# A change to a kernel

A Trainium2 kernel in Tile. Each change is traced through the code before it is run; then its result is given, and at the end why.

## The inputs

From the reference program:

~~~python
D_MODEL = 1024
BATCH = 1
SEQ = 2048
DEPTH = 1
N_META = 16
D_SSD = D_MODEL
SSD_HEAD_DIM = 64
SSD_HEADS = D_SSD // SSD_HEAD_DIM
SSD_GROUPS = 4
SSD_STATE = 128
SSD_CONV_K = 4
SSD_CHUNK = 128
SSD_CONV_DIM = D_SSD + 2 * SSD_GROUPS * SSD_STATE
GLA_HEADS = 4
GLA_DK = D_MODEL // 2
GLA_DV = D_MODEL
GLA_HEAD_K = GLA_DK // GLA_HEADS
GLA_HEAD_V = GLA_DV // GLA_HEADS
GLA_GATE_RANK = 16
GLA_GATE_TEMP = 16.0
GLA_CHUNK = 64
N_BRANCH = 2
D_BRANCH = D_MODEL
IN_WIDTHS = (
    D_SSD,
    SSD_CONV_DIM,
    SSD_HEADS,
    GLA_DK,
    GLA_DK,
    GLA_DV,
    GLA_DV,
    GLA_GATE_RANK,
    N_BRANCH * D_MODEL,
)
N_IN = sum(IN_WIDTHS)
EPS = 1e-6
kernel_name = "hybrid_ssd_gla_gated_merge"
_drawn_inputs = setup_inputs
def setup_inputs(seed: int = 0) -> dict:
    key = jax.random.key(seed)
    ks = jax.random.split(key, 16)
    f32 = jnp.float32
    nrm = jax.random.normal
    x = nrm(ks[0], (BATCH, SEQ, D_MODEL), f32)
    meta_tokens = nrm(ks[1], (N_META, D_MODEL), f32)
    norm_w = 1.0 + 0.02 * nrm(ks[2], (DEPTH, D_MODEL), f32)
    w_in = nrm(ks[3], (DEPTH, D_MODEL, N_IN), f32) * D_MODEL ** -0.5
    conv_w = nrm(ks[4], (DEPTH, SSD_CONV_K, SSD_CONV_DIM), f32) * SSD_CONV_K ** -0.5
    conv_b = 0.02 * nrm(ks[5], (DEPTH, SSD_CONV_DIM), f32)
    dt_init = jnp.exp(jax.random.uniform(ks[6], (DEPTH, SSD_HEADS), f32,
                                         minval=math.log(1e-3), maxval=math.log(1e-1)))
    dt_bias = dt_init + jnp.log(-jnp.expm1(-dt_init))
    a_log = jnp.log(jax.random.uniform(ks[7], (DEPTH, SSD_HEADS), f32, minval=1.0, maxval=16.0))
    d_skip = 1.0 + 0.1 * nrm(ks[8], (DEPTH, SSD_HEADS), f32)
    ssd_norm_w = 1.0 + 0.02 * nrm(ks[9], (DEPTH, D_SSD), f32)
    gla_gate_w2 = nrm(ks[10], (DEPTH, GLA_GATE_RANK, GLA_DK), f32) * GLA_GATE_RANK ** -0.5
    gla_gate_b = 0.5 * nrm(ks[11], (DEPTH, GLA_DK), f32)
    gla_norm_w = 1.0 + 0.02 * nrm(ks[12], (DEPTH, GLA_HEAD_V), f32)
    w_branch = nrm(ks[13], (DEPTH, N_BRANCH, D_BRANCH, D_MODEL), f32) * D_BRANCH ** -0.5
    w_out = nrm(ks[14], (DEPTH, D_MODEL, D_MODEL), f32) * D_MODEL ** -0.5
    final_norm_w = 1.0 + 0.02 * nrm(ks[15], (D_MODEL,), f32)
    return {"x": x, "meta_tokens": meta_tokens, "norm_w": norm_w, "w_in": w_in,
            "conv_w": conv_w, "conv_b": conv_b, "dt_bias": dt_bias, "a_log": a_log,
            "d_skip": d_skip, "ssd_norm_w": ssd_norm_w, "gla_gate_w2": gla_gate_w2,
            "gla_gate_b": gla_gate_b, "gla_norm_w": gla_norm_w, "w_branch": w_branch,
            "w_out": w_out, "final_norm_w": final_norm_w}
def setup_inputs(seed=0):
    import zlib
    import numpy as np
    out = dict(_drawn_inputs(seed))
    spreads = {}
    factors = {'norm_w': 3.013,
     'conv_b': 19.448,
     'ssd_norm_w': 200.0,
     'gla_norm_w': 106.192,
     'final_norm_w': 23.433,
     'd_skip': 62.073}
    for name, (base, spread) in spreads.items():
        noise = np.random.default_rng([zlib.crc32(name.encode()), seed]).standard_normal(out[name].shape)
        drawn = base * np.exp(spread * noise) if base else spread * noise
        out[name] = __import__('jax').numpy.asarray(drawn.astype(out[name].dtype))
    for name, factor in factors.items():
        out[name] = (out[name] * factor).astype(out[name].dtype)
    return out
~~~

## The kernel

This version passes the check below. Parts that the changes do not touch are left out, as marked.

~~~python
from contextlib import ExitStack
import concourse.bass as bass
import concourse.tile as tile
from concourse import mybir
from concourse._compat import with_exitstack
F32 = mybir.dt.float32
F32R = mybir.dt.float32r
BF16 = mybir.dt.bfloat16
U8 = mybir.dt.uint8
AF = mybir.ActivationFunctionType
ALU = mybir.AluOpType
P = 128
D = 1024
KT = 8
META = 16
BLK = 512
NCH = BLK // P
SG = 4
GH = 4
NH = 16
EPS = 1e-6
NWR = 3
NSQ = 5
NT4 = 5
NACT = 8
NC1 = 8
NAS = 6
LATE_G = 2
LEVELS = (64, 32, 16, 8, 4, 2)
NMSK = len(LEVELS) + 1
QSCALE = 128.0 ** -0.5
ITEMP = 1.0 / 16.0
T_SSD = 0
T_GLA = 16
T_GATE = 32
@with_exitstack
def trunk_kernel(ctx: ExitStack, tc: tile.TileContext, xm, xmt, w_feat, w_tok, w_zm, w_br, w_o,
                 cf32, cmsk, pvec, fnw, hvec, gw2, out):
    nc = tc.nc
    seq = xm.shape[0] - META
    nblk = seq // BLK
    cnt = [0]
    def mk(pool, shape, dt, tag, **kw):
        cnt[0] += 1
        return pool.tile(shape, dt, tag=tag, name=f"{tag}_{cnt[0]}", **kw)
    base = ctx.enter_context(tc.tile_pool(name="base", bufs=1))
    wdram = ctx.enter_context(tc.tile_pool(name="wdram", bufs=1, space=bass.MemoryType.DRAM))
    dpool = ctx.enter_context(tc.tile_pool(name="dpool", bufs=2, space=bass.MemoryType.DRAM))
    mhalf = base.tile([P, 4], F32, name="mhalf")
    nc.vector.memset(mhalf, -0.5)
    def left(name):
        return wdram.tile([P, BLK], F32, tag=name, name=name, bufs=1)
    u_left = [[left(f"u_{b}_{kt}") for kt in range(KT)] for b in range(nblk)]
    y_left = [[[left(f"y{n}_{b}_{kt}") for kt in range(KT)] for b in range(nblk)] for n in range(2)]
    HB = BLK // 2
    UNIT = 2 * BLK
    nsb = seq // UNIT
    def make_sums(pool, tag, nb, braw, sums, j, c, store):
        cs = slice(c * HB, (c + 1) * HB)
        pair = [mk(pool, [P, 512], F32, tag, bufs=nb).rearrange("p (i c) -> p i c", i=2) for _ in range(2)]
        for r, (k, t) in zip((t[:, i] for t in pair for i in range(2)), ((0, 1), (0, 0), (1, 1), (1, 0))):
            nc.sync.dma_start(r, braw(4 * k + j, t)[:, cs])
        yield
        (b12, b11), (b22, b21) = [(t[:, 0], t[:, 1]) for t in pair]
        for o, x, y in ((b11, b12, b11), (b12, b22, b12), (b22, b22, b11), (b21, b21, b22)):
            nc.gpsimd.tensor_tensor(o, x, y, op=ALU.subtract)
        yield
        for dst, src in zip(sums, pair):
            store.dma_start(dst[j][:, :, cs], src)
    def new_sums(name):
        return [[wdram.tile([P, 2, BLK], F32, tag=f"{name}_t{i}_{j}", name=f"{name}_t{i}_{j}", bufs=1)
                 for j in range(4)] for i in range(2)]
    def braw_u(s):
        return lambda k, t: u_left[2 * s + t][k]
    def braw_y(n, s):
        return lambda k, t: y_left[n][2 * s + t][k]
    def braw_o(k, t):
        return w_o[t, :, k * BLK:(k + 1) * BLK]
# ... lines 79 to 82 left out
    late = []
# ... lines 84 to 91 left out
    ueven = ctx.enter_context(tc.tile_pool(name="ueven", bufs=KT))
    inputs = ctx.enter_context(ExitStack())
    spool = inputs.enter_context(tc.tile_pool(name="spool", bufs=2))
    uodd = inputs.enter_context(tc.tile_pool(name="uodd", bufs=KT))
    wpool = inputs.enter_context(tc.tile_pool(name="wpool", bufs=3))
    first = ctx.enter_context(ExitStack())
    def pool1(name, bufs):
        return first.enter_context(tc.tile_pool(name=name, bufs=bufs, side="right"))
    bpool, wk, sm, const = pool1("bpool", 1), pool1("wk", 2), pool1("sm", 4), pool1("const", 1)
    pj = ctx.enter_context(tc.tile_pool(name="pj", bufs=3, space=bass.MemoryType.PSUM))
    pt = ctx.enter_context(tc.tile_pool(name="pt", bufs=3, space=bass.MemoryType.PSUM))
    pc = ctx.enter_context(tc.tile_pool(name="pc", bufs=2, space=bass.MemoryType.PSUM))
    def bank(pool, tag):
        return mk(pool, [P, 512], F32, tag)
    cst = const.tile([P, 4, P], F32, name="cst")
# ... lines 107 to 109 left out
    pv = const.tile([P, 118], F32, name="pv")
# ... lines 111 to 117 left out
    ones_r = const.tile([P, P], F32R, name="ones_r")
# ... lines 119 to 122 left out
    s_ssd = const.tile([P, SG, 256], F32, name="s_ssd")
    s_gla = const.tile([P, GH, 256], F32, name="s_gla")
    tails = const.tile([P, 16, 3], F32, name="tails")
    nc.vector.memset(tails, 0.0)
    kept, unsaved = {}, []
    def load_w(key, src):
# ... lines 129 to 132 left out
        else:
# ... lines 134 to 137 left out
            kept[key] = wdram.tile([P, 2, n], F32, tag="k_" + key, name="k_" + key, bufs=1)
# ... lines 139 to 141 left out
    def load_raw(src):
        raw = mk(wpool, [P, 512], F32, "wr", bufs=NWR)[:, :src.shape[-1]]
        nc.sync.dma_start(raw, src)
        return raw
    def save(n):
        while len(unsaved) > n:
            nc.sync.dma_start(*unsaved.pop(0))
    def accum(ps, stat, mov, first, last, **kw):
        (sh, sl), (mh, ml) = stat, mov
        nc.tensor.matmul(ps, sh, mh, start=first, stop=False, **kw)
        nc.tensor.matmul(ps, sh, ml, start=False, stop=False, **kw)
        nc.tensor.matmul(ps, sl, mh, start=False, stop=last, **kw)
    def proj_feat(key, src, segs, moving):
        pss = [bank(pj, "pj") for _ in segs]
        for half in range(2):
            h, lo = load_w(f"{key}_{half}", src[:, half * 512:(half + 1) * 512])
            for k4 in range(4):
                kt = half * 4 + k4
                cs = slice(k4 * P, (k4 + 1) * P)
                for ps, (a, n) in zip(pss, segs):
                    accum(ps[:, :n], (h[:, cs], lo[:, cs]), moving(kt, a, n), kt == 0, kt == KT - 1)
        return pss
    def proj_tok(key, src, u, starts, banks, width=256, per=2, sub=None):
        nq = KT // per
        opened = set()
# ... lines 167 to 179 left out
    def halves_of(pool, tag):
        bks = [bank(pool, tag) for _ in range(2)]
        return bks, [(i // 2, bks[i // 2][:, i % 2 * 256:(i % 2 + 1) * 256]) for i in range(4)]
    def rstd_of(ssq, n, scale):
        r = mk(sm, [P, 4], F32, "rstd")
        nc.vector.tensor_scalar(r[:, :n], ssq, scale, EPS, op0=ALU.mult, op1=ALU.add)
        nc.gpsimd.tensor_tensor(r[:, :n], r[:, :n], mhalf[:, :n], op=ALU.pow)
        return r
    def split(h, lo, src):
        nc.scalar.activation(h, src, AF.Copy)
        nc.vector.tensor_tensor(lo, src, h.bitcast(F32), op=ALU.subtract)
    def u_tile(b):
        return mk(uodd, [P, 2, BLK], F32R, "uo") if b % 2 else mk(ueven, [P, 2, META + BLK], F32R, "ue")
    def load_u(b):
# ... lines 194 to 196 left out
        u = []
        def rows_load(r0, n, i=None):
            xt = mk(wk, [P, D], F32, "tok4", bufs=NT4) if i is None else mk(spool, [P, META + BLK], F32, "acc")[:, :BLK]
            nc.sync.dma_start(xt[:n], xm[r0:r0 + n, :] if i is None else xm[r0:r0 + n, i * BLK:(i + 1) * BLK])
            return xt
        def rstd_rows(ss, n):
            r = mk(sm, [P, 1], F32, "rs1")
            nc.vector.tensor_scalar(r[:n], ss[:n], 1.0 / D, EPS, op0=ALU.mult, op1=ALU.add)
            nc.gpsimd.tensor_tensor(r[:n], r[:n], mhalf[:n, 0:1], op=ALU.pow)
            return r
        def rows_rstd(r0, n, vector):
            ss = mk(sm, [P, 1], F32, "ss")
            xt = rows_load(r0, n)
            if vector:
                nc.vector.scalar_tensor_tensor(xt[:n], xt[:n], 1.0, xt[:n], op0=ALU.mult, op1=ALU.mult,
                                               accum_out=ss[:n])
            else:
                nc.scalar.activation(xt[:n], xt[:n], AF.Square, accum_out=ss[:n])
            return rstd_rows(ss, n)
# ... lines 216 to 265 left out
    def fetch_u(b):
        next_u[b] = yield from load_u(b)
# ... lines 268 to 270 left out
    hv = const.tile([P, 2, NH], F32, name="hv")
    nc.sync.dma_start(hv, hvec)
    hcw = const.tile([P, 16, 4], F32, name="hcw")
    nc.vector.tensor_scalar(hcw, conv_w, 0.5, None, op0=ALU.mult)
    hcb = const.tile([P, 16], F32, name="hcb")
    nc.vector.tensor_scalar(hcb, conv_b, 0.5, None, op0=ALU.mult)
    hsw = const.tile([P, 8], F32, name="hsw")
    nc.vector.tensor_scalar(hsw, ssd_w, 0.5, None, op0=ALU.mult)
    hgw = const.tile([P, 2], F32, name="hgw")
    nc.vector.tensor_scalar(hgw, gla_w, 0.5, None, op0=ALU.mult)
    nega = const.tile([P, NH], F32, name="nega")
    nc.scalar.activation(nega, hv[:, 1], AF.Exp)
    nc.vector.tensor_scalar(nega, nega, -1.0, None, op0=ALU.mult)
    w2 = const.tile([48, 512], F32R, name="w2")
    msk = const.tile([P, NMSK, P], U8, name="msk")
    def late_constants():
        w2r = mk(wk, [P, META + BLK], F32, "act", bufs=NACT)[:48, :512]
        for i in range(3):
            nc.sync.dma_start(w2r[16 * i:16 * i + 16, :], gw2)
        nc.scalar.activation(w2, w2r, AF.Copy)
        nc.vector.tensor_tensor(w2[32:48], w2r[32:48], w2[32:48].bitcast(F32), op=ALU.subtract)
        mstg = mk(wk, [P, D], F32, "tok4", bufs=NT4)[:, :NMSK * P]
        nc.sync.dma_start(mstg, cmsk)
        nc.vector.tensor_copy(msk.rearrange("p l t -> p (l t)"), mstg)
# ... lines 295 to 317 left out
        def t80(tag):
            return mk(sm, [P, 5, NH], F32, tag, bufs=1)[:, :nck]
# ... lines 320 to 327 left out
        nc.scalar.activation(e, e, AF.Exp, scale=-1.0)
# ... lines 329 to 338 left out
        ps = bank(pt, "pt")
        nc.tensor.matmul(ps[:, :nck * NH], tri, x.rearrange("p c h -> p (c h)"), start=True, stop=True)
        nc.vector.tensor_copy(tkc[:, :nck].rearrange("p c h -> p (c h)"), ps[:, :nck * NH])
        ps = bank(pt, "pt")
# ... lines 343 to 354 left out
        ps = bank(pt, "pt")
# ... lines 356 to 407 left out
        for ps, dst in done:
# ... lines 409 to 432 left out
    def fetch_cb(o, g, c):
        cbs[g, c] = cb = mk(spool, [P, 4, P], F32, "cb", bufs=3)
        nc.scalar.dma_start(cb, o.cumd[4 * g:4 * g + 4, c * P:(c + 1) * P].unsqueeze(0).to_broadcast([P, 4, P]))
    def ssd_scan(o, g, feats, zs):
# ... lines 437 to 442 left out
        def hb(t, n):
            return t.unsqueeze(2).to_broadcast([n, 4, 64])
# ... lines 445 to 453 left out
        def meta_state():
            ps = bank(pc, "pc")
            nc.tensor.matmul(ps[:, :256], btm[:META], xw[:META].rearrange("p a c -> p (a c)"),
                             start=True, stop=True)
            nc.vector.tensor_copy(s_ssd[:, g], ps[:, :256])
# ... lines 459 to 466 left out
        ssq = mk(sm, [P, 4], F32, "ssq")
        held = {}
        def before(c):
# ... lines 470 to 484 left out
            bt = mk(wk, [P, P], F32, "bt")
            nc.scalar.activation(bt, ps[:, 256:384], AF.Copy)
            dm = mk(wk, [P, 4, P], F32, "sq", bufs=NSQ)
            for h in range(4):
                nc.scalar.activation(dm[:, h], cb[:, h], AF.Relu, scale=-1.0,
                                     bias=tkc[:, ci, 4 * g + h:4 * g + h + 1])
            nc.scalar.activation(dm, dm, AF.Exp, scale=-1.0)
            nc.vector.tensor_tensor(dm, dm, scm[:, c].unsqueeze(1).to_broadcast([P, 4, P]), op=ALU.mult)
            held[c] = xdt, xw, bt, dm
        def after(c):
            a = m0 + c * P
            ci = ci0 + c
            xdt, xw, bt, dm = held.pop(c)
            py = bank(pc, "pc")
            for h in range(4):
                nc.tensor.matmul(py[:, h * 64:(h + 1) * 64], dm[:, h], xdt[:, h], start=True, stop=True)
            nc.tensor.matmul(py[:, 256:512], cf[:, a:a + P], s_ssd[:, g], start=True, stop=True)
            pst = bank(pc, "pc")
            nc.tensor.matmul(pst[:, :256], bt, xw.rearrange("p a c -> p (a c)"), start=True, stop=True)
            sv = s_ssd[:, g].rearrange("p (h c) -> p h c", c=64)
            nc.gpsimd.tensor_tensor(sv, sv, hb(dec[:, ci, hs], P), op=ALU.mult)
            nc.vector.tensor_tensor(s_ssd[:, g], s_ssd[:, g], pst[:, :256], op=ALU.add)
            yo = mk(wk, [P, 4, 64], F32, "c1", bufs=NC1)
            nc.vector.tensor_tensor(yo, py[:, 256:512].rearrange("p (h c) -> p h c", c=64),
                                    hb(ecu[:, ci, hs], P), op=ALU.mult)
            yof = yo.rearrange("p a c -> p (a c)")
            nc.vector.tensor_tensor(yof, yof, py[:, 0:256], op=ALU.add)
            nc.vector.tensor_tensor(yof, yof, yt[:, c], op=ALU.add)
            nc.vector.tensor_tensor(yt[:, c], yof, zs[:, c], op=ALU.mult)
            jk = mk(wk, [P, 256], BF16, "junk", bufs=1)
            nc.scalar.activation(jk, yt[:, c], AF.Square, accum_out=ssq[:, c:c + 1])
        before(0)
        yield
# ... lines 518 to 525 left out
        yield
        r = rstd_of(ssq, 4, 1.0 / 1024)
        for c in range(NCH):
            nc.scalar.activation(yt[:, c], yt[:, c], AF.Identity, scale=r[:, c:c + 1])
        yield
        for j in range(2):
# ... lines 532 to 534 left out
            yo = mk(wk, [P, BLK], F32, "gg", bufs=4)
            nc.scalar.activation(yo, ps, AF.Identity, scale=hsw[:, 2 * g + j:2 * g + j + 1])
            nc.scalar.dma_start(y_left[0][o.b][2 * g + j], yo)
    def gla_proj(o, h):
# ... lines 539 to 541 left out
        ps, = proj_feat(f"g{t0}", w_feat[t0], o.segs_real, o.mov)
        nc.scalar.activation(qs[:, :BLK], ps, AF.Copy, scale=QSCALE)
        yield
        kf = mk(wk, [P, META + BLK], F32, "act", bufs=NACT)
        for ps, (a, n) in zip(proj_feat(f"g{t0 + 1}", w_feat[t0 + 1], o.segs_all, o.mov), o.segs_all):
# ... lines 547 to 549 left out
        vl = mk(wk, [P, NCH, 256], F32R, "tok4", bufs=NT4)
        vm = None
        pss, places = halves_of(pj, "pj")
        if m0:
            vm = mk(wk, [P, 256], F32, "c1", bufs=NC1)[:META]
            pv5 = bank(pt, "pt")
            places.append((2, pv5[:, :256]))
        yield from proj_tok(f"v{h}", w_tok[SG + h], o.u, o.starts + [0] * o.ci0, places)
        last, gs = o.b == nblk - 1 and h >= LATE_G, []
        if last:
            begin(gla_scan(o, h, qs, kf, (vh, vl), vm, gs, h == GH - 1))
        if m0:
            nc.scalar.activation(vm, pv5[:META, :256], AF.Copy)
        for r, ps in enumerate(pss):
            split(*[t[:, 2 * r:2 * r + 2].rearrange("p c f -> p (c f)") for t in (vh, vl)], ps)
        yield
        if last and h < GH - 1:
            late_g.append(gla_gates(o, h, gs))
            return
        for gen in late_g:
            yield from gen
        late_g.clear()
        yield from gla_gates(o, h, gs)
        if not last:
            begin(gla_scan(o, h, qs, kf, (vh, vl), vm, gs))
    late_g = []
    def gla_gates(o, h, gs):
        t0 = T_GLA + 4 * h
        for j in range(2):
            ps, = proj_feat(f"g{t0 + 2 + j}", w_feat[t0 + 2 + j], o.segs_real, o.mov)
            gg = mk(wk, [P, BLK], F32, "gg", bufs=4)
            nc.scalar.activation(gg, ps, AF.Tanh, scale=0.5)
            nc.vector.scalar_tensor_tensor(gg, gg, 1.0, ps, op0=ALU.add, op1=ALU.mult)
            gs.append(gg)
            yield
    def gla_scan(o, h, qs, kf, vt, vm, gs, last=False):
        m0, tt = o.m0, o.tt
        gf = o.g_all[:, h, :tt]
# ... lines 588 to 592 left out
        gl = mk(sm, [P, NCH + 1], F32, "gl")
        nc.scalar.activation(gl[:, :NCH], grc[:, :, P - 1], AF.Copy, scale=ITEMP)
        if m0:
            nc.scalar.activation(gl[:, NCH:], gf[:, META - 1:META], AF.Copy, scale=ITEMP)
            nc.scalar.activation(kd[:, :META], gf[:, :META], AF.Exp, scale=-ITEMP, bias=gl[:, NCH:])
        for c in range(NCH):
            cs = slice(m0 + c * P, m0 + (c + 1) * P)
            nc.scalar.activation(kd[:, cs], gf[:, cs], AF.Exp, scale=-ITEMP, bias=gl[:, c:c + 1])
        nc.vector.tensor_tensor(kd[:, :tt], kd[:, :tt], kf[:, :tt], op=ALU.mult)
        egl = mk(sm, [P, NCH], F32, "egl")
        nc.scalar.activation(egl, gl[:, :NCH], AF.Exp)
        qg = mk(wk, [P, META + BLK], F32, "act", bufs=NACT)[:, :BLK]
        nc.scalar.activation(qg, gr, AF.Exp, scale=ITEMP)
        nc.vector.tensor_tensor(qg, qg, q, op=ALU.mult)
        xa = mk(wk, [P, 2, P], F32, "c1", bufs=NC1)
        kqs = {}
        def level_in(half):
            nb = BLK // (2 * half)
            npc = P // (2 * half)
            def view(t):
                return t.rearrange("p (b two h) -> p b two h", two=2, h=half)
            def view5(t):
                return t.rearrange("p (r o b two h) -> p r o b two h", o=2, b=npc, two=2, h=half)
# ... lines 616 to 618 left out
            nc.vector.tensor_tensor(
                ex.rearrange("p (b s) -> p b s", s=2 * half), gr.rearrange("p (b s) -> p b s", s=2 * half),
                view(gr)[:, :, 0, half - 1:half].to_broadcast([P, nb, 2 * half]), op=ALU.subtract)
            nc.scalar.activation(ev[:, :, 0], ev[:, :, 0], AF.Exp, scale=-ITEMP)
            nc.scalar.activation(ev[:, :, 1], ev[:, :, 1], AF.Exp, scale=ITEMP)
            nc.vector.tensor_tensor(view(kq)[:, :, 0], ev[:, :, 0], view(k)[:, :, 0], op=ALU.mult)
            for i in range(2):
# ... lines 626 to 628 left out
        def level_out(half):
            kq = kqs.pop(half)
            ps = bank(pc, "pc")
            for r in range(2):
                nc.tensor.matmul(ps[:, r * P:(r + 1) * P], kq[:, 2 * r * P:(2 * r + 1) * P],
                                 kq[:, (2 * r + 1) * P:(2 * r + 2) * P], start=True, stop=True)
            pv2 = ps[:, :256].rearrange("p (r t) -> p r t", t=P)
            if half == 64:
                nc.scalar.activation(xa, pv2, AF.Copy)
            else:
                mi = msk[:, LEVELS.index(half)].unsqueeze(1).to_broadcast([P, 2, P])
                nc.vector.copy_predicated(xa, mi, pv2)
        level_in(64)
        yield
        if m0:
            ps = bank(pt, "pt")
            nc.tensor.transpose(ps[:META, :P], kd[:, :META], ident)
            btm = mk(wk, [P, P], F32, "bt")
            nc.scalar.activation(btm[:META], ps[:META, :P], AF.Copy)
        kdt = []
        def turn_keys():
            ps = bank(pt, "pt")
            for c in range(NCH):
                nc.tensor.transpose(ps[:, c * P:(c + 1) * P], kd[:, m0 + c * P:m0 + (c + 1) * P], ident)
            kdt.extend(mk(wk, [P, NCH, P], F32R, "kdt", bufs=2) for _ in range(2))
            split(*[t.rearrange("p c t -> p (c t)") for t in kdt], ps)
        if not last:
            turn_keys()
        level_in(32)
# ... lines 658 to 660 left out
        if m0:
            ps = bank(pc, "pc")
            nc.tensor.matmul(ps[:, :256], btm[:META], vm, start=True, stop=True)
            nc.vector.tensor_copy(s_gla[:, h], ps[:, :256])
        level_out(32)
# ... lines 666 to 672 left out
        def halves(t):
            return t.rearrange("p (r o b two) -> p r o b two", o=2, b=P // 2, two=2)
        pn = mk(wk, [P, 2, P // 2, 2], F32, "c1", bufs=NC1)
        for i in range(2):
            eo = pn[:, :, :, 1 - i]
            nc.vector.tensor_tensor(eo, halves(gr)[:, :, i, :, 1], halves(gr)[:, :, i, :, 0], op=ALU.subtract)
        nc.scalar.activation(pn, pn, AF.Exp, scale=ITEMP)
        for i in range(2):
            eo = pn[:, :, :, 1 - i]
# ... lines 682 to 686 left out
        for src, n, tg, nb in ((pn.rearrange("p r b o -> p (r b o)"), 256, "c1", NC1), (pd, BLK, "sq", NSQ)):
            hl = [mk(wk, [P, n], F32R, tg, bufs=nb) for _ in range(2)]
            split(*hl, src)
            parts.append((hl, n))
        yield
        level_out(2)
        sums_ = []
        for hl, n in parts:
            ps = bank(pt, "pt")
            for i in range(2):
                nc.tensor.matmul(ps[:, :n], ones_r, hl[i], start=i == 0, stop=i == 1)
            sums_.append(ps)
        nc.vector.copy_predicated(xa, msk[:, len(LEVELS)].unsqueeze(1).to_broadcast([P, 2, P]),
                                  sums_[0][:, :256].rearrange("p (r t) -> p r t", t=P))
        att = mk(wk, [P, NCH, P], F32, "sq", bufs=NSQ)
# ... lines 702 to 708 left out
        yield
        if last:
            turn_keys()
        ps = bank(pt, "pt")
# ... lines 713 to 715 left out
        def advance(c0):
            inc = bank(pc, "pc").rearrange("p (c f) -> p c f", c=2)
            for i in range(2):
                accum(inc[:, i], [t[:, c0 + i] for t in kdt], [t[:, c0 + i] for t in vt], True, True)
            for i in range(2):
                c = c0 + i
                states.append(mk(wk, [P, 256], F32, "c1", bufs=NC1) if c < NCH - 1 else s_gla[:, h])
                nc.vector.scalar_tensor_tensor(states[c + 1], states[c], egl[:, c:c + 1], inc[:, i],
                                               op0=ALU.mult, op1=ALU.add)
        states = [s_gla[:, h]]
        advance(0)
        yield
        ot = mk(wk, [P, NCH, 256], F32, "ot", bufs=1)
        ssq = mk(sm, [P, 4], F32, "ssq")
        for c0 in range(0, NCH, 2):
            two = range(c0, c0 + 2)
            po = bank(pc, "pc").rearrange("p (c f) -> p c f", c=2)
            for i, c in enumerate(two):
                nc.tensor.matmul(po[:, i], qg[:, c * P:(c + 1) * P], states[c], start=True, stop=False)
                accum(po[:, i], [t[:, c] for t in atp], [t[:, c] for t in vt], False, True)
            if c0 == 0:
                advance(2)
            nc.scalar.activation(ot[:, c0:c0 + 2], po, AF.Copy)
            for i, c in enumerate(two):
                jk = mk(wk, [P, 256], BF16, "junk", bufs=1)
                nc.scalar.activation(jk, po[:, i], AF.Square, accum_out=ssq[:, c:c + 1])
            yield
        r = rstd_of(ssq, 4, 1.0 / 256)
        for c in range(NCH):
            nc.scalar.activation(ot[:, c], ot[:, c], AF.Identity, scale=r[:, c:c + 1])
        yield
        for j in range(2):
# ... lines 748 to 755 left out
    def begin(gen):
        begun.append(gen)
    def step():
        running.extend(begun)
        begun.clear()
        for gen in list(running):
            if next(gen, running) is running:
                running.remove(gen)
    def beside_unit(key):
        for j in range(4):
            for c in range(2):
                yield from make_sums(wpool, "wr", NWR, *sums[key], j, c, nc.scalar)
                yield
    early_b = {}
    def first_b():
        loaded = []
        for n in range(KT + 1):
            if n < KT:
                raw = mk(wpool, [P, 512], F32, "wr", bufs=NWR)
                nc.sync.dma_start(raw, u_left[0][n])
                loaded.append(raw)
            if n:
                t = u_tile(0)[:, :, :BLK]
                split(t[:, 0], t[:, 1], loaded[n - 1])
                early_b[1 + (n - 1) // 4, (n - 1) % 4] = t
            yield
    ordered = ExitStack()
    ordered.enter_context(tc.manual_schedule(engines={mybir.EngineType.PE, mybir.EngineType.SP}))
    for b in range(nblk):
        o = new_block(b, next_u[b])
# ... lines 786 to 798 left out
    def pool2(name, bufs, **kw):
        return ctx.enter_context(tc.tile_pool(name=name, bufs=bufs, reuse_waits="tile", **kw))
    bpl = {6: pool2("bops6", 4)}
    rpl = pool2("raws", 1)
    apl = pool2("aops", 6)
    bt_raws = {"early": (rpl, "br0", 1)}
    g_left = [[left(f"g_{b}_{i}") for i in range(16)] for b in range(nblk)]
    p_left = [[left(f"p_{b}_{d}") for d in range(KT)] for b in range(nblk)]
    m_left = [[wdram.tile([P, 4, BLK], F32, tag=f"m_{b}_{j}", name=f"m_{b}_{j}", bufs=1) for j in range(2)]
              for b in range(nblk)]
    class Stage:
        def __init__(self, name, key, npairs, araw, fetch, use):
            self.name, self.npairs, self.araw, self.fetch, self.use = name, npairs, araw, fetch, use
            self.braw, self.sums = sums[key]
            self.b, self.braws, self.a, self.araws, self.ps, self.snap = {}, {}, {}, {}, {}, {}
        def load_b(self, p, j):
            src = {1: lambda j: self.braw(j, 0), 2: lambda j: self.braw(4 + j, 0), 3: lambda j: self.braw(4 + j, 1),
                   4: lambda j: self.sums[1][j][:, 1], 5: lambda j: self.sums[0][j][:, 1],
                   6: lambda j: self.sums[1][j][:, 0], 7: lambda j: self.sums[0][j][:, 0]}[p]
            pool, tag, nb = bt_raws.get("all") or bt_raws["early"]
            raw = self.braws[p, j] = mk(pool, [P, BLK], F32, tag, bufs=nb)
            nc.sync.dma_start(raw, src(j))
        def prep_b(self, p, j):
            raw = self.braws[p, j]
            t = u_tile(0)[:, :, :BLK] if p < 3 else mk(bpl[p], [P, 2, BLK], F32R, f"b{p}")
            nc.scalar.activation(t[:, 0], raw, AF.Copy)
            nc.vector.tensor_tensor(t[:, 1], raw, t[:, 0].bitcast(F32), op=ALU.subtract)
            self.b[p, j] = t
        def load_a(self, n):
            def raw(i, j):
                t = mk(rpl, [P, 4, P], F32, "ar", bufs=8)
                nc.sync.dma_start(t, self.araw(n, i, j))
                return t
            self.araws[n] = [raw(0, 0), raw(1, 0), raw(1, 1), raw(0, 1)]
            self.a[n] = {1: self.araws[n][0], 2: self.araws[n][3]}
        def sum_a(self, n):
            a11, a21, a22, a12 = self.araws.pop(n)
            s1, s2, s4 = [mk(rpl, [P, 4, P], F32, "as", bufs=NAS) for _ in range(3)]
            nc.gpsimd.tensor_tensor(s1, a21, a22, op=ALU.add)
            nc.gpsimd.tensor_tensor(s2, s1, a11, op=ALU.subtract)
            nc.gpsimd.tensor_tensor(a21, a11, a21, op=ALU.subtract)
            nc.gpsimd.tensor_tensor(s4, a12, s2, op=ALU.subtract)
            self.a[n].update({3: s4, 4: a22, 5: s1, 6: s2, 7: a21})
        def prep_a(self, n, p):
            src = self.a[n][p]
            t = mk(apl, [P, 2, 4, P], F32R, "a")
            nc.scalar.activation(t[:, 0], src, AF.Copy)
            latest[:] = [nc.vector.tensor_tensor(t[:, 1], src, t[:, 0].bitcast(F32), op=ALU.subtract)]
            self.a[n][p] = t
        def product(self, n, p, early=False):
            key, pool, tag = {1: ("a", pj, "pj"), 6: ("a",) * 3, 5: ("a",) * 3, 3: ("a",) * 3, 2: ("c", pc, "pc"),
                              7: ("b", pt, "pt"), 4: ("b",) * 3}[p]
            if p in (1, 2, 7):
                self.ps[n, key] = bank(pool, tag)
            ps = self.ps[n, key]
            a = self.a[n][p]
            for j in range(4):
                bt = self.b[p, j]
                accum(ps, (a[:, 0, j], a[:, 1, j]), (bt[:, 0], bt[:, 1]), p in (1, 2, 7) and j == 0, j == 3,
                      skip_group_check=True)
            if p in (1, 6, 5):
                if early and p == 6:
                    return
                self.snapshot(n, p, early)
            if p in DONE:
                key, sn = {2: ("c", 1), 5: ("b", 5), 4: ("b", 6), 3: ("a", None)}[p]
                self.use(n, *DONE[p], self.ps[n, key], self.snap.get((n, sn)))
        def snapshot(self, n, p, early=False):
            sn = (mk(rpl, [P, 4, P], F32, "as", bufs=NAS).rearrange("p k c -> p (k c)") if early
                  else mk(opl, [P, BLK], F32, "sn", bufs=6))
            nc.scalar.activation(sn, self.ps[n, "a"], AF.Copy)
            self.snap[n, p] = sn
    latest, later = [], []
    DONE = {2: (0, 0), 5: (1, 1), 4: (1, 0), 3: (0, 1)}
    stores = []
    def store(dst, src):
        stores.append((dst, src))
    def io():
        return mk(opl, [P, BLK], F32, "io", bufs=8)
    def total(ps, snap):
        if snap is None:
            return ps
        nc.vector.tensor_tensor(snap, snap, ps, op=ALU.add)
        return snap
    def gate_stage(s):
        def use(n, i, t, ps, snap):
            x = total(ps, snap)
            th = io() if snap is None else snap
            nc.scalar.activation(th, x, AF.Tanh, scale=0.5)
            store(g_left[2 * s + t][2 * n + i], th)
        return Stage(f"gate{s}", ("g", s), 8,
                     lambda n, i, j: w_feat[T_GATE + 2 * n + i, :, j * BLK:(j + 1) * BLK].rearrange(
                         "p (k c) -> p k c", c=P), lambda n, i, t: None, use)
    def branch_stage(s, nb):
        got = {}
        def fetch(n, i, t):
            d, b = 2 * n + i, 2 * s + t
            th = io()
            nc.sync.dma_start(th, g_left[b][nb * 8 + d])
            part = None
            if nb:
                part = io()
                nc.sync.dma_start(part, p_left[b][d])
            got[n, i, t] = th, part
        def use(n, i, t, ps, snap):
            d, b = 2 * n + i, 2 * s + t
            th, part = got.pop((n, i, t))
            x = total(ps, snap)
            nc.vector.scalar_tensor_tensor(th, th, 1.0, x, op0=ALU.add, op1=ALU.mult)
            if nb == 0:
                store(p_left[b][d], th)
            else:
                nc.vector.tensor_tensor(part, part, th, op=ALU.add)
                store(m_left[b][d // 4][:, d % 4], part)
        return Stage(f"br{nb}{s}", ("b", nb, s), 4,
                     lambda n, i, j: w_br[nb * 8 + 2 * n + i, :, j * BLK:(j + 1) * BLK].rearrange(
                         "p (k c) -> p k c", c=P), fetch, use)
    def out_stage():
        fns, res, ssq = [], {}, {}
        def last_row(n, i, t):
            return (n, i, t) == (seq // (2 * P) - 1, 0, 1)
        def fetch(n, i, t):
            r0 = (2 * n + i) * P
            r = res[n, i, t] = io()
            nc.sync.dma_start(r, xm[META + r0:META + r0 + P, t * BLK:(t + 1) * BLK])
            if t and len(fns) < 2:
                for hf in range(2):
                    fns.append(mk(opl, [P, BLK], F32, "br", bufs=5))
                    nc.sync.dma_start(fns[hf], fnw[:, hf * BLK:(hf + 1) * BLK].to_broadcast([P, BLK]))
        def use(n, i, t, ps, snap):
            r0 = (2 * n + i) * P
            r = res[n, i, t]
            if snap is not None:
                nc.vector.scalar_tensor_tensor(r, snap, 0.5, r, op0=ALU.mult, op1=ALU.add)
            latest[:] = [nc.vector.scalar_tensor_tensor(r, ps, 0.5, r, op0=ALU.mult, op1=ALU.add)]
            first = (n, i) not in ssq
            if first:
                ssq[n, i] = mk(spl, [P, 2], F32, "ssf")
            q = ssq[n, i]
            jk = mk(spl, [P, BLK], BF16, "junk", bufs=1)
            nc.scalar.activation(jk, r, AF.Square, accum_out=q[:, t:t + 1])
            if last_row(n, i, t):
                scale(n, i, t)
                finish(n, i, t)
        def scale(n, i, t):
            q = ssq[n, i]
            nc.vector.tensor_tensor(q[:, 0:1], q[:, 0:1], q[:, 1:2], op=ALU.add)
            nc.vector.tensor_scalar(q[:, 0:1], q[:, 0:1], 1.0 / D, EPS, op0=ALU.mult, op1=ALU.add)
            nc.gpsimd.tensor_tensor(q[:, 0:1], q[:, 0:1], mhalf[:, 0:1], op=ALU.pow)
        def finish(n, i, t):
            r0 = (2 * n + i) * P
            q = ssq[n, i][:, 0:1]
            if last_row(n, i, t):
                for hf in (1 - t, t):
                    o = res[n, i, hf]
                    nc.vector.tensor_tensor(o, o, fns[hf], op=ALU.mult)
                nc.scalar.activation(res[n, i, 1 - t], res[n, i, 1 - t], AF.Identity, scale=q)
                nc.vector.tensor_scalar(res[n, i, t], res[n, i, t], q, None, op0=ALU.mult)
            else:
                for hf in range(2):
                    o = res[n, i, hf]
                    nc.vector.scalar_tensor_tensor(o, o, q, fns[hf], op0=ALU.mult, op1=ALU.mult)
            for hf in (1 - t, t):
                store(out[r0:r0 + P, hf * BLK:(hf + 1) * BLK], res[n, i, hf])
        def behind(fn, *row):
            with tc.issue_after(latest[0].ins):
                fn(*row)
        for i, (n, p) in enumerate(out_order):
            row = n, *DONE.get(p, (0, 0))
            if p in (3, 4) and not last_row(*row):
                later.append((min(i + 1, len(out_order) - 1), lambda row=row: behind(scale, *row)))
                later.append((min(i + 3, len(out_order) - 1), lambda row=row: behind(finish, *row)))
        return Stage("out", ("o",), seq // (2 * P),
                     lambda n, i, j: m_left[(2 * n + i) // 4][j][:, :, (2 * n + i) % 4 * P:((2 * n + i) % 4 + 1) * P],
                     fetch, use)
    PS = (1, 2, 6, 7, 5, 3, 4)
    def pairs_of(npairs, last=False):
        return [(n + i, p) for n in range(0, npairs, 2)
                for p in (PS[:5] + (4, 3) if last and n == npairs - 2 else PS) for i in range(2)]
    out_order = pairs_of(seq // (2 * P), True)
    stages = []
    for s in range(nsb):
        stages += [gate_stage(s), branch_stage(s, 0), branch_stage(s, 1)]
    stages.append(out_stage())
    order, begins = [], []
    for st in stages:
        begins.append(len(order))
        order += [(st, *np) for np in (out_order if st is stages[-1] else pairs_of(st.npairs))]
    NEARLY = 6
    AHEAD, LOAD = 5, 9
    todo = {}
    def at(pos, fn):
        pos = max(pos, -1)
        todo.setdefault(int(pos // 1), []).append((pos, fn))
    def load_sum_a(st, n):
        st.load_a(n)
        st.sum_a(n)
    for i, (st, n, p) in enumerate(order):
        if p == 1 and i >= NEARLY:
            at(i - LOAD + (n % 2), lambda st=st, n=n: load_sum_a(st, n))
    for si, st in enumerate(stages):
        for q in range(0 if si else 12, 28):
            p, j = PS[q // 4], q % 4
            pos = begins[si] - 12 + 0.8 * q if si else {3: -0.5, 4: 5.5, 5: 6.5, 6: 8.5}[q // 4]
            at(pos - (4 if si else 0.1), lambda st=st, p=p, j=j: st.load_b(p, j))
            at(pos, lambda st=st, p=p, j=j: st.prep_b(p, j))
    for i, (st, n, p) in enumerate(order):
        if i >= NEARLY:
            at(i - AHEAD if i >= AHEAD + NEARLY else -0.95 + 0.1 * i, lambda st=st, n=n, p=p: st.prep_a(n, p))
        if p in DONE:
            at(i - 2, lambda st=st, n=n, p=p: st.fetch(n, *DONE[p]))
    for i, fn in later:
        at(begins[-1] + i, fn)
    for key, st in zip(late, (stages[0], stages[-4])):
        i, end = begins[stages.index(st)] + 9, begins[stages.index(st) + 1] - 16
        for j in range(4):
            for c in range(2):
                def begin_sums(key=key, j=j, c=c, pos=i + (end - i) * (2 * j + c) / 8):
                    def gen():
                        yield from make_sums(opl, "io", 8, *sums[key], j, c, nc.scalar)
                    g = gen()
                    for k in range(3):
                        at(pos + 2 * k, lambda: next(g, None))
                begin_sums()
    def run(i):
        for _, fn in sorted(todo.get(i, []), key=lambda e: e[0]):
            fn()
    def flush(due):
        for dst, src in due:
            nc.scalar.dma_start(dst, src)
    st = stages[0]
    st.b.update(early_b)
    def b_ops(j):
        st.load_b(6, j)
        st.prep_b(6, j)
    def early(n, p):
        st.product(n, p, True)
        flush(stores)
        stores.clear()
    between = {
        0: [lambda: st.load_a(0), lambda: st.load_a(1), lambda: st.load_b(6, 0)],
        1: [],
        2: [lambda: st.prep_a(0, 1), lambda: st.prep_a(1, 1)],
        3: [lambda: early(0, 1), lambda: st.prep_a(0, 2)],
        4: [lambda: st.sum_a(0), lambda: early(1, 1), lambda: st.prep_a(1, 2)],
        5: [lambda: early(0, 2), lambda: st.prep_b(6, 0), lambda: st.load_b(6, 1)],
        6: [lambda: early(1, 2), lambda: st.sum_a(1), lambda: st.prep_b(6, 1), lambda: st.load_b(6, 2)],
        7: [lambda: st.prep_a(0, 6), lambda: st.prep_b(6, 2), lambda: st.load_b(6, 3)],
        8: [lambda: st.prep_b(6, 3), lambda: early(0, 6), lambda: st.prep_a(1, 6)],
        9: [lambda: early(1, 6)],
    }
    k = 0
    while running or begun or k in between:
        for fn in between.get(k, []):
            fn()
        if running or begun:
            step()
        k += 1
    ordered.close()
    first.close()
    bpl.update({p: pool2(f"bops{p}", 4, side="right") for p in (7, 5, 3, 4)})
    opl, spl = pool2("outs", 1, side="right"), pool2("small", 4, side="right")
    bt_raws["all"] = opl, "br", 5
    for n in range(2):
        st.snapshot(n, 6)
    with tc.manual_schedule(engines={mybir.EngineType.SP}):
        run(-1)
        for i, (st, n, p) in enumerate(order):
            if i >= NEARLY:
                due, stores[:] = stores[:], []
                st.product(n, p)
                flush(due)
            run(i)
        for dst, src in stores:
            nc.sync.dma_start(dst, src)
def _layout(inputs):
    import numpy as np
    x = np.asarray(inputs["x"])[0]
    xm = np.concatenate([np.asarray(inputs["meta_tokens"]), x], axis=0)
    w_in = np.asarray(inputs["w_in"])[0]
    f = w_in.dtype
    def tiles(w, width):
        n = w.shape[1] // width
        t = w.reshape(KT, P, n, width).transpose(2, 1, 0, 3)
        return np.ascontiguousarray(t.reshape(n, P, KT * width))
    o_z, o_xs, o_b, o_c, o_dt = 0, 1024, 2048, 2560, 3072
    o_q, o_k, o_v, o_g, o_a, o_m = 3088, 3600, 4112, 5136, 6160, 6176
    def cols(o, n):
        return w_in[:, o:o + n]
    feat = []
    for g in range(SG):
        feat += [cols(o_xs + g * 256, 256), cols(o_b + g * P, P), cols(o_c + g * P, P)]
    for h in range(GH):
        feat += [cols(o_q + h * P, P), cols(o_k + h * P, P), cols(o_g + h * 256, 256)]
    feat += [cols(o_m, 2048)]
    w_zm = tiles(np.concatenate([cols(o_z, 256), cols(o_dt, 16), cols(o_a, 16)], axis=1), 288)[0]
    w_feat = tiles(np.concatenate(feat, axis=1), P)
    w_tok = tiles(np.concatenate([cols(o_z, 1024), cols(o_v, 1024)], axis=1), 256)
    wb = np.asarray(inputs["w_branch"])[0]
    w_br = np.concatenate([tiles(wb[0], P), tiles(wb[1], P)], axis=0)
    w_o = tiles(np.asarray(inputs["w_out"])[0], 512)
    idx = np.arange(P)
    cf32 = np.zeros((P, 4, P), f)
    cf32[:, 0] = np.eye(P)
    cf32[:, 1] = idx[None, :] >= idx[:, None]
    row, col = idx[:, None], idx[None, :]
    cf32[:, 2] = col > row
    cf32[:, 3] = col < row
    cmsk = np.zeros((P, NMSK, P), f)
    cmsk[:, 0] = np.eye(P)
    for i, h in enumerate(LEVELS + (1,)):
        if i:
            cmsk[:, i] = (row // (2 * h) == col // (2 * h)) & (row // h != col // h)
    def pcol(v):
        return v.reshape(-1, P).T
    cw = np.asarray(inputs["conv_w"])[0]
    cb = np.asarray(inputs["conv_b"])[0]
    order = []
    for g in range(SG):
        order += [2 * g, 2 * g + 1, 8 + g, 12 + g]
    cw_t = cw.reshape(4, 16, P)[:, order].transpose(2, 1, 0).reshape(P, 64)
    cb_t = cb.reshape(16, P)[order].T
    d_skip = np.broadcast_to(np.asarray(inputs["d_skip"])[0][None], (P, NH))
    pvec = np.concatenate([pcol(np.asarray(inputs["norm_w"])[0]), cw_t, cb_t,
                           pcol(np.asarray(inputs["ssd_norm_w"])[0]), pcol(np.asarray(inputs["gla_norm_w"])[0]),
                           pcol(np.asarray(inputs["gla_gate_b"])[0]), d_skip], axis=1)
    hvec = np.stack([np.asarray(inputs["dt_bias"])[0], np.asarray(inputs["a_log"])[0]])
    hvec = np.broadcast_to(hvec[None], (P, 2, NH))
    xmt = np.ascontiguousarray(xm.T.reshape(KT, P, -1).transpose(1, 0, 2))
    return {"xm": xm, "xmt": xmt, "w_feat": w_feat, "w_tok": w_tok, "w_zm": w_zm, "w_br": w_br, "w_o": w_o, "cf32": cf32, "cmsk": cmsk.reshape(P, -1),
            "pvec": pvec, "fnw": np.asarray(inputs["final_norm_w"])[None], "hvec": hvec,
            "gw2": np.asarray(inputs["gla_gate_w2"])[0]}
def kernel(**inputs):
    import numpy as _np
    import concourse.bacc as _bacc
    from concourse.bass_utils import run_bass_kernel_spmd as _run
    nc = _bacc.Bacc("TRN2", target_bir_lowering=False, num_devices=1)
    arrays, args = {}, []
    for name, a in _layout(inputs).items():
        a = _np.ascontiguousarray(a)
        arrays[f"in_{name}"] = a
        args.append(nc.dram_tensor(f"in_{name}", a.shape, mybir.dt.from_np(a.dtype), kind="ExternalInput").ap())
    shape = inputs["x"].shape
    args.append(nc.dram_tensor("out_h", shape[1:], F32, kind="ExternalOutput").ap())
    with tile.TileContext(nc, schedule_with_timeline_sim=True) as tc:
        trunk_kernel(tc, *args)
    r = _run(nc, [arrays], core_ids=[0])
    return r.results[0]["out_h"].reshape(shape)
~~~

## The check

Each version is built for the chip and then run in the instruction-level simulator with its race detector on. The run must end, and the outputs must be finite and agree with the reference within bounds. A version can fail by a data race, a semaphore race, a deadlock, NaN or inf, wrong values, a read of memory that it has not written, or a refusal by the build. The simulator fills memory that was never written with NaN and refuses most reads of bytes that still belong to an earlier tile. Tile gives a tile its slot at its first write; tiles of one tag take their slots in the order in which the code first writes them, while other ready work may be reordered; a deadlock over slots is found when the kernel is built.

## Change 1, to the kernel above

~~~diff
--- before.py
+++ after.py
@@ -852,6 +852,14 @@
                 self.ps[n, key] = bank(pool, tag)
             ps = self.ps[n, key]
             a = self.a[n][p]
+            if (self, n, p) == order[-1]:
+                for c in (slice(0, HB), slice(HB, BLK)):
+                    for j in range(4):
+                        bt = self.b[p, j]
+                        accum(ps[:, c], (a[:, 0, j], a[:, 1, j]), (bt[:, 0, c], bt[:, 1, c]), False, j == 3,
+                              skip_group_check=True)
+                    self.use(n, *DONE[p], ps, None, c)
+                return
             for j in range(4):
                 bt = self.b[p, j]
                 accum(ps, (a[:, 0, j], a[:, 1, j]), (bt[:, 0], bt[:, 1]), p in (1, 2, 7) and j == 0, j == 3,
@@ -868,7 +876,7 @@
                   else mk(opl, [P, BLK], F32, "sn", bufs=6))
             nc.scalar.activation(sn, self.ps[n, "a"], AF.Copy)
             self.snap[n, p] = sn
-    latest, later = [], []
+    latest, later, order = [], [], []
     DONE = {2: (0, 0), 5: (1, 1), 4: (1, 0), 3: (0, 1)}
     stores = []
     def store(dst, src):
@@ -914,9 +922,7 @@
                      lambda n, i, j: w_br[nb * 8 + 2 * n + i, :, j * BLK:(j + 1) * BLK].rearrange(
                          "p (k c) -> p k c", c=P), fetch, use)
     def out_stage():
-        fns, res, ssq = [], {}, {}
-        def last_row(n, i, t):
-            return (n, i, t) == (seq // (2 * P) - 1, 0, 1)
+        fns, res, ssq, at_once = [], {}, {}, []
         def fetch(n, i, t):
             r0 = (2 * n + i) * P
             r = res[n, i, t] = io()
@@ -925,49 +931,67 @@
                 for hf in range(2):
                     fns.append(mk(opl, [P, BLK], F32, "br", bufs=5))
                     nc.sync.dma_start(fns[hf], fnw[:, hf * BLK:(hf + 1) * BLK].to_broadcast([P, BLK]))
-        def use(n, i, t, ps, snap):
-            r0 = (2 * n + i) * P
+        def use(n, i, t, ps, snap, cols=None):
             r = res[n, i, t]
             if snap is not None:
                 nc.vector.scalar_tensor_tensor(r, snap, 0.5, r, op0=ALU.mult, op1=ALU.add)
-            latest[:] = [nc.vector.scalar_tensor_tensor(r, ps, 0.5, r, op0=ALU.mult, op1=ALU.add)]
             first = (n, i) not in ssq
             if first:
-                ssq[n, i] = mk(spl, [P, 2], F32, "ssf")
+                ssq[n, i] = mk(spl, [P, 3], F32, "ssf")
             q = ssq[n, i]
             jk = mk(spl, [P, BLK], BF16, "junk", bufs=1)
-            nc.scalar.activation(jk, r, AF.Square, accum_out=q[:, t:t + 1])
-            if last_row(n, i, t):
-                scale(n, i, t)
-                finish(n, i, t)
+            c = cols or slice(0, BLK)
+            k = t + (c.start > 0)
+            latest[:] = [nc.vector.scalar_tensor_tensor(r[:, c], ps[:, c], 0.5, r[:, c], op0=ALU.mult, op1=ALU.add)]
+            nc.scalar.activation(jk[:, c], r[:, c], AF.Square, accum_out=q[:, k:k + 1])
+            row = n, i, t
+            if row == at_once[-1] or (first and (n, i) in [w[:2] for w in at_once[1:]]):
+                if k < 2:
+                    nc.vector.tensor_tensor(r[:, c], r[:, c], fns[t][:, c], op=ALU.mult)
+                if k == 1:
+                    mean(q)
+                if k == 2:
+                    last = nc.vector.scalar_tensor_tensor(q[:, 0:1], q[:, 2:3], 1.0 / D, q[:, 0:1],
+                                                          op0=ALU.mult, op1=ALU.add)
+                    nc.gpsimd.tensor_tensor(q[:, 0:1], q[:, 0:1], mhalf[:, 0:1], op=ALU.pow)
+                    with tc.issue_after(last.ins):
+                        nc.vector.tensor_tensor(r[:, c], r[:, c], fns[t][:, c], op=ALU.mult)
+                    finish(*row)
+            elif row in at_once:
+                scale(*row)
+                finish(*row)
+        def mean(q):
+            nc.vector.tensor_tensor(q[:, 0:1], q[:, 0:1], q[:, 1:2], op=ALU.add)
+            nc.vector.tensor_scalar(q[:, 0:1], q[:, 0:1], 1.0 / D, EPS, op0=ALU.mult, op1=ALU.add)
         def scale(n, i, t):
             q = ssq[n, i]
-            nc.vector.tensor_tensor(q[:, 0:1], q[:, 0:1], q[:, 1:2], op=ALU.add)
-            nc.vector.tensor_scalar(q[:, 0:1], q[:, 0:1], 1.0 / D, EPS, op0=ALU.mult, op1=ALU.add)
+            mean(q)
             nc.gpsimd.tensor_tensor(q[:, 0:1], q[:, 0:1], mhalf[:, 0:1], op=ALU.pow)
         def finish(n, i, t):
             r0 = (2 * n + i) * P
             q = ssq[n, i][:, 0:1]
-            if last_row(n, i, t):
-                for hf in (1 - t, t):
-                    o = res[n, i, hf]
-                    nc.vector.tensor_tensor(o, o, fns[hf], op=ALU.mult)
-                nc.scalar.activation(res[n, i, 1 - t], res[n, i, 1 - t], AF.Identity, scale=q)
-                nc.vector.tensor_scalar(res[n, i, t], res[n, i, t], q, None, op0=ALU.mult)
+            early, late = res[n, i, 1 - t], res[n, i, t]
+            if (n, i, t) in at_once[1:]:
+                nc.scalar.activation(early, early, AF.Identity, scale=q)
+                if (n, i, t) == at_once[-1]:
+                    nc.vector.tensor_scalar(late, late, q, None, op0=ALU.mult)
+                else:
+                    nc.vector.scalar_tensor_tensor(late, late, q, fns[t], op0=ALU.mult, op1=ALU.mult)
             else:
-                for hf in range(2):
-                    o = res[n, i, hf]
-                    nc.vector.scalar_tensor_tensor(o, o, q, fns[hf], op0=ALU.mult, op1=ALU.mult)
-            for hf in (1 - t, t):
-                store(out[r0:r0 + P, hf * BLK:(hf + 1) * BLK], res[n, i, hf])
+                for o, fn in ((early, fns[1 - t]), (late, fns[t])):
+                    nc.vector.scalar_tensor_tensor(o, o, q, fn, op0=ALU.mult, op1=ALU.mult)
+            for hf, o in ((1 - t, early), (t, late)):
+                store(out[r0:r0 + P, hf * BLK:(hf + 1) * BLK], o)
         def behind(fn, *row):
             with tc.issue_after(latest[0].ins):
                 fn(*row)
         for i, (n, p) in enumerate(out_order):
             row = n, *DONE.get(p, (0, 0))
-            if p in (3, 4) and not last_row(*row):
-                later.append((min(i + 1, len(out_order) - 1), lambda row=row: behind(scale, *row)))
-                later.append((min(i + 3, len(out_order) - 1), lambda row=row: behind(finish, *row)))
+            if p in (3, 4) and i + 4 < len(out_order):
+                later.append((i + 1, lambda row=row: behind(scale, *row)))
+                later.append((i + 3, lambda row=row: behind(finish, *row)))
+            elif p in (3, 4):
+                at_once.append(row)
         return Stage("out", ("o",), seq // (2 * P),
                      lambda n, i, j: m_left[(2 * n + i) // 4][j][:, :, (2 * n + i) % 4 * P:((2 * n + i) % 4 + 1) * P],
                      fetch, use)
@@ -980,7 +1004,7 @@
     for s in range(nsb):
         stages += [gate_stage(s), branch_stage(s, 0), branch_stage(s, 1)]
     stages.append(out_stage())
-    order, begins = [], []
+    begins = []
     for st in stages:
         begins.append(len(order))
         order += [(st, *np) for np in (out_order if st is stages[-1] else pairs_of(st.npairs))]
@@ -1061,7 +1085,7 @@
     bt_raws["all"] = opl, "br", 5
     for n in range(2):
         st.snapshot(n, 6)
-    with tc.manual_schedule(engines={mybir.EngineType.SP}):
+    with tc.manual_schedule(engines={mybir.EngineType.PE, mybir.EngineType.SP}):
         run(-1)
         for i, (st, n, p) in enumerate(order):
             if i >= NEARLY:
~~~

### Trace

1. Hunks in order.
- `product`: the last entry of `order` runs as two column halves, 0:256 and 256:512, of bank `ps` (tag "pj"). Each half has `start=False` and is followed by `use(..., c)`.
- `order` is created earlier, beside `latest, later`.
- `last_row` is removed and the list `at_once` is added.
- `use`: gains `cols`. Tag "ssf" grows from [P,2] to [P,3]. The "junk" tile is now allocated before the vector add, `r`, `ps` and `jk` are sliced, and `fns[t]` is applied early for some rows.
- `mean` is split out of `scale`.
- `finish`: three cases chosen by `at_once`.
- The `later` loop: rows with `i + 4 < len(out_order)` stay deferred and the rest go to `at_once`.
- `begins = []` only.
- The final `manual_schedule` now covers PE as well as SP.

2. Contents of `at_once`. seq = 2048, so npairs = 8 and `out_order` has 56 entries. For the pair n = 6, 7 the order of p is (1,2,6,7,5,4,3). Indices are 42,43 for p=1; 44,45 for p=2; 46,47 for p=6; 48,49 for p=7; 50,51 for p=5; 52 (6,4); 53 (7,4); 54 (6,3); 55 (7,3). The test `i + 4 < 56` holds up to i = 51. With DONE[4] = (1,0) and DONE[3] = (0,1), `at_once` = [(6,1,0), (7,1,0), (6,0,1), (7,0,1)]. `order[-1]` is (out, 7, 3), which gives row (7,0,1) = `at_once[-1]`. The last deferred row is i = 41, finished at 44, so dropping the `min` changes no index.

3. Does each half get `fns` exactly once? For (n,1) the first use is p=5 with t=1, and the second is p=4 with t=0. For (n,0) the first is p=2 with t=0, and the second is p=3 with t=1.
- (6,1): (6,1) is not in `at_once[1:]`, so there is no early multiply. At (6,1,0) `elif row in at_once` runs `scale` and `finish`. The `else` branch multiplies `early` by `q` and `fns[1]`, and `late` by `q` and `fns[0]`. Correct.
- (7,1): at p=5 `first` is true and k=1, so `r *= fns[1]` follows the Square.
- (6,0): at p=2, k=0, `r *= fns[0]`. At (6,0,1) `first` is false, so `scale` and `finish` run. `early` gets `q` only, and `late` gets `q` and `fns[1]`. Correct.
- (7,0): at p=2, k=0, `r *= fns[0]`. The two halves follow in step 5.
The multiplications by `fns` add up for these rows. The `k == 1` branch needs a separate look for (7,1).

4. Who has written `q` when `mean(q)` runs for (7,1,1)? At index 51, `product(7, 5)` calls `use(7, 1, 1, ps, snap)` with `cols=None`.
- `(7,1) not in ssq` holds, because DONE gives i=1 only for p=5 and p=4, and (7,4) comes at index 53. So `first` is true and a fresh [P,3] "ssf" tile is made.
- c = slice(0,512), so `k = t + (c.start > 0)` = 1 + 0 = 1.
- The Square writes `accum_out=q[:, 1:2]`, column 1 only.
- `row == at_once[-1]` is false, since (7,1,1) differs from (7,0,1). The second clause is `first and (n, i) in [w[:2] for w in at_once[1:]]`, and that list is [(7,1), (6,0), (7,0)]. It contains (7,1), so the branch is entered.
- `if k == 1: mean(q)` runs. Its first line is `tensor_tensor(q[:, 0:1], q[:, 0:1], q[:, 1:2], op=ALU.add)`, which reads `q[:, 0:1]`.
Column 0 of this tile is first meant to be written at index 53 by the Square of (7,1,0) with k=0. No line writes it before index 51. The pool `spl` has 4 bufs. The "ssf" tiles are created two per n, so this is the sixteenth: order (0,0),(1,0),(0,1),(1,1),…,(6,0),(7,0),(6,1),(7,1). Its slot was used by earlier tiles of the tag, whose column 0 was written by `scale`. The bytes read therefore still belong to an earlier tile, and the simulator refuses such a read. This happens on every schedule.

5. The halves of (7,0,1), with t=1 and `first` false.
- First half: k=1. The Square writes `q[:,1]`, `r[:, 0:256] *= fns[1]`, and `mean(q)` reads column 0 (written at index 45 with k=0) and column 1. The result is (q0+q1)/D + EPS.
- Second half: k=2. The Square writes `q[:,2]`, then `q0 = q2/D + q0`, then pow, then `r[:, 256:512] *= fns[1]`, and `finish` scales both tiles by `q`.
Every column is written before it is read, and the arithmetic equals the full mean plus EPS.

6. PSUM in the split product. Bank "a" was opened by p=1 with `start=True` over all 512 columns and 128 partitions, so the written-bits are set everywhere. The Trainium skill, page "PSUM — Partial Sum Buffer", states that a matmul without the first flag adds where the bit is set, so each half accumulates correctly. The same page warns that a VectorE read and a TensorE write to one bank collide even on disjoint columns. Here the vector read of `ps[:, 0:256]` and the matmuls into `ps[:, 256:512]` share a tile, and Tile serializes a same-bank pair of two engines within one tensor. The second half waits for that read. That read depends only on the first half's matmuls and on the fetch of `r`, so no cycle forms.

7. Slots. The "ssf" tiles live at the end are (6,0), (7,0), (6,1), (7,1), which is four for four bufs.
- (6,0) at index 44 needs a free slot. Rows (4,0) and (5,0) at p=3 sit at indices 38 and 39, and they finish at 41 and 42.
- (4,1) and (5,1) finish at 43 and 44, before 50 and 51.
The releases precede the needs. For the "junk" tile with `bufs=1`, each Square writes it in code order on ScalarE, and the slot is taken at that write. The "io" tiles are held no longer than before, because `finish` now comes at once for the last four rows.

8. PE in code order. The matmuls of this phase come only from `product`. The operands are issued ahead by `at(i - AHEAD, prep_a)` and `prep_b`, and each bank is released by `use` or `snapshot` in an earlier or the same product. Bank "a" (pj, 3 bufs) has two live tiles per pair, "b" (pt, 3 bufs) has two, and "c" (pc, 2 bufs) is freed inside p=2. A matmul thus waits only on work traced before it. Lines 79-91 and 786-798 are left out and are not guessed at.

9. Operand legality. The new `scalar_tensor_tensor` on `q` uses SBUF fp32 [P,1] operands that start at partition 0. The `pow` on GpSimd touches SBUF only. The vector add has one PSUM input. `fns` is filled at the first fetch with t=1, long before index 44. `order +=` extends the same list that `product` closes over.

10. Weighing. One fault is certain: `mean(q)` at (7,1,1) reads `q[:, 0:1]` of a fresh "ssf" tile whose column 0 has not been written under that tile. If that read were let through, the Square at index 53 would write column 0 again and could hide it from the output. The slot is a reused one, however, so the stale bytes should be refused. The build should succeed, since steps 6 to 8 show no cycle. The forecast is a stop at index 51 of the out stage on a read of memory that still holds another tile's data.

Verdict before the run: it reads memory that it has not written, or goes out of bounds (chance of passing: 5 in 100).

### Result

The version read memory that it had not written, or went out of bounds.

~~~text
RuntimeError: Attempt to read data for sbuf tensor ssf_4434_24551 (id: 3551) accessed memory that's potentially conflicting with
  - ssf_4388_24243 (line 45, id: 3511)
~~~

## Trying a fix

Step 4 of the trace found it: `ssf_4434` is the [P,3] tile made for row (7,1,1) at index 51, where `mean(q)` reads unwritten column 0. Those bytes conflict with the earlier `ssf_4388` of line 45. The mean must wait for `scale` at (7,1,0).

~~~diff
--- before.py
+++ after.py
@@ -949,5 +949,5 @@
                 if k < 2:
                     nc.vector.tensor_tensor(r[:, c], r[:, c], fns[t][:, c], op=ALU.mult)
-                if k == 1:
+                if k == 1 and not first:
                     mean(q)
                 if k == 2:
~~~

Within this branch, `k == 1 and not first` leaves only the first half of (7,0,1), whose columns 0 and 1 are written. Row (7,1) gets its mean once, from `scale` at index 53, after both columns. Its early product with `fns[1]` stays. No tile or slot count changes. What remains is a second fault in the two-half product or the PE order, which the refused read may have hidden; the recounts in steps 5 to 8 make that unlikely. Chance of passing: 88 in 100.

The patched version passed the check.

The run confirms the one-line guard: the refused read is gone, and the split product, the early `fns` multiplies and PE in the manual schedule all pass with "ssf" still at four slots. It does not show what hardware does, as the patched version was not run on a chip. The patch cures the fault, adds no order and gives up only a call whose result no output used.

## Why change 1 failed

The deciding rule is the checker's, shown in the message: most reads of bytes still owned by an earlier tile are refused, and this add's read is one of them. In the passing kernel the same add stood in `scale`, which ran only after both Squares of a row. By the code the fault would not reach the output: the Square at index 53 writes column 0 again through `accum_out`, before `scale` reads it (chip not run).

The trace in hindsight. The forecast was right, and step 4 decided it. Its numbers recount: index 51, k = 1, sixteenth tile, 4 slots. The first run reached the simulator, so the build found no cycle over slots, as steps 7 and 8 expected. The patched version keeps the split product, the half-wise sums and PE in the manual schedule, which bears out steps 5, 6 and 8 in the simulator only. It also keeps four slots for "ssf", which bears out the fit in step 7. Step 8 named the left-out lines and did not lean on them. The trace named no second fault, and the second run showed none.

To carry over. When a branch is keyed on a derived index such as `k` and entered through an `or` of two row conditions, list every row that reaches it. For each row, check which columns of a freshly made statistics tile are written before the branch reads them.
